# A change to a kernel

A Trainium2 kernel in raw Bass. Each change is traced through the code before it is run; then its result is given, and at the end why.

## The inputs

From the reference program:

~~~python
D_MODEL = 1024
BATCH = 1
SEQ = 512
DEPTH = 2
HEAD_DIM = 64
Q_BLOCK = 128
EPS = 1e-6
NEG_INF = -1e30
A_HEADS = 8
A_PATTERNS = ((128, 1), (512, 4), (2048, 16))
B_HEADS = 4
B_DK = 64
B_DV = 128
B_GATE_RANK = 16
B_GATE_TAU = 16.0
B_CHUNK = 64
C_HEADS = 8
C_KV_HEADS = 2
C_WINDOW = 128
D_HEADS = 8
D_Q_RANK = 384
D_KV_RANK = 256
D_NOPE = 64
D_ROPE = 32
D_V = 64
ROPE_BASE = 10000.0
D_FF = -(-8 * D_MODEL // (3 * 256)) * 256
L0_IN_SIZES = (A_HEADS * HEAD_DIM, A_HEADS * HEAD_DIM, A_HEADS * HEAD_DIM,
               B_HEADS * B_DK, B_HEADS * B_DK, B_HEADS * B_DV, B_HEADS * B_DV, B_GATE_RANK)
L0_IN = sum(L0_IN_SIZES)
L0_MIX = A_HEADS * HEAD_DIM + B_HEADS * B_DV
L1_IN_SIZES = (C_HEADS * HEAD_DIM, C_KV_HEADS * HEAD_DIM, C_KV_HEADS * HEAD_DIM,
               D_Q_RANK, D_KV_RANK, D_ROPE)
L1_IN = sum(L1_IN_SIZES)
L1_MIX = C_HEADS * HEAD_DIM + D_HEADS * D_V
N_EVEN = (DEPTH + 1) // 2
N_ODD = DEPTH // 2
GRID_W = 64
CTX_LEN = 256
N_MIXERS = 2
def setup_inputs(seed=0):
    out = dict(first_inputs(seed))
    for name, value in second_inputs(seed + 1).items():
        if name != "x":
            out[name + "_2"] = value
    return out
def setup_inputs(seed=0):
    import zlib
    import numpy as np
    out = dict(_drawn_inputs(seed))
    spreads = {}
    factors = {'norm_ffn_post': 3.097,
     'gla_norm': 3.304,
     'mla_q_norm': 8.0,
     'mla_kv_norm': 7.469,
     'ctx_2': 2.899,
     'c_ctx_2': 3.631,
     'norm1_g_2': 2.757,
     'norm2_g_2': 3.103,
     'ga_b_in_2': 8.0,
     'ga_ln_g_2': 8.0,
     'ga_ln_b_2': 8.0,
     'ga_b_s_2': 5.233,
     'ga_b_out_2': 8.0,
     'rw_w1_2': 8.0,
     'rw_w2_2': 8.0,
     'rw_a0_2': 3.274,
     'rw_a1_2': 6.447,
     'rw_a2_2': 6.36,
     'rw_k_k_2': 172.128,
     'rw_k_a_2': 2.945,
     'rw_ln_g_2': 6.78,
     'rw_ln_b_2': 62.059,
     'moe_b_grp_2': 8.0,
     'moe_b_exp_2': 8.0,
     'swa_sinks': 24.155}
    for name, (base, spread) in spreads.items():
        noise = np.random.default_rng([zlib.crc32(name.encode()), seed]).standard_normal(out[name].shape)
        drawn = base * np.exp(spread * noise) if base else spread * noise
        out[name] = jnp.asarray(drawn.astype(out[name].dtype))
    for name, factor in factors.items():
        out[name] = (out[name] * factor).astype(out[name].dtype)
    return out
~~~

## The kernel

This version passes the check below. Parts that the changes do not touch are left out, as marked.

~~~python
import math
from contextlib import ExitStack
import numpy as np
import concourse.bass as bass
from concourse import mybir
F32 = mybir.dt.float32
F32R = mybir.dt.float32r
I32 = mybir.dt.int32
ACT = mybir.ActivationFunctionType
ALU = mybir.AluOpType
AX = mybir.AxisListType
P = 128
D = 1024
SEQ = 512
CTX = 256
ALL = SEQ + CTX
KD = D // P
NT = SEQ // P
NA = ALL // P
BANK = 512
EPS = 1e-6
class Stage:
# ... lines 23 to 29 left out
    def sb(self, name, shape, dt=F32):
        return self.stack.enter_context(self.nc.sbuf_tensor(f"{self.name}_{name}", shape, dt))
    def ps(self, name, shape, dt=F32):
        return self.stack.enter_context(self.nc.psum_tensor(f"{self.name}_{name}", shape, dt))
    def sem(self, name):
        s = self.nc.alloc_semaphore(f"{self.name}_{name}")
        self.sems.append(s)
        return s
    def block(self):
        return self.nc.Block()
# ... lines 40 to 50 left out
    def __init__(self, eng, sem, base=0):
        self.eng, self.sem, self.base, self.n = eng, sem, base, 0
# ... lines 53 to 62 left out
def project(nc, name, hT, n_tok, jobs, const=None, parts=None, mix=None):
# ... lines 64 to 76 left out
        stored, mixed = st.sem("stored"), st.sem("mixed")
# ... lines 78 to 169 left out
            def _(act):
                ends("act", act, nc.scalar, Chain(act, act_step), act_done)
            @block.vector
            def _(dve):
                if mix:
                    h, xx, mu = mix
                    for k in range(len(ks)):
                        nc.vector.scalar_tensor_tensor(out=hT[:, k, :], in0=xx[:, k, :], scalar=mu[:, k:k + 1], in1=h[:, k, :],
                                                       op0=ALU.mult, op1=ALU.add).then_inc(mixed, 1)
                ends("dve", dve, nc.vector, Chain(dve, dve_step), dve_done)
def project_split(nc, name, hT, n_tok, jobs, const=None, parts=None, mix=None):
# ... lines 181 to 184 left out
        w_hi, w_lo = ([st.sb(f"w_{n}{u}", [P, BANK], F32R) for u in range(2)] for n in ("hi", "lo"))
        x_hi, x_lo = ([st.sb(f"x_{n}{u}", [P, hT.shape[2]], F32R) for u in range(2)] for n in ("hi", "lo"))
# ... lines 187 to 192 left out
        stored, mixed = st.sem("stored"), st.sem("mixed")
# ... lines 194 to 262 left out
            def _(pool):
                for t, (c, k) in enumerate(steps):
                    width = jobs[c]["w"].shape[1]
                    pool.wait_ge(w_hi_made, t + 1)
                    nc.gpsimd.tensor_tensor(w_lo[t % 2][:, 0:width], w[t % RAW][:, 0:width], w_hi[t % 2][:, 0:width], ALU.subtract).then_inc(w_lo_made, 1)
# ... lines 268 to 304 left out
def copy_to(dest, columns=None):
    def epi(which, engine, chain, j, n0, ps):
        ps = ps[:, 0:columns or ps.shape[1]]
        if which == "act":
            return engine.activation(dest(j, n0), ps, ACT.Copy)
        return engine.tensor_copy(dest(j, n0), ps)
    return epi
def norm_transpose(nc, name, S, tiles, hT, cols=None, rows=None, h_dram=None, scaled=True, lo=None):
    T = len(tiles)
# ... lines 314 to 413 left out
                def _(sp):
                    for t in range(T):
                        sp.wait_ge(xn_ready, t + 1)
                        sp.dma_start(h_dram[t * P:(t + 1) * P, :], xn[t % 2][:]).then_inc(stored[t % 2], 16)
                    for u in range(min(2, T)):
                        sp.wait_ge(stored[u], 16 * ((T - u + 1) // 2))
def residual_norm(nc, name, S, y, x_tiles, gain_row):
    T = len(x_tiles)
# ... lines 422 to 431 left out
            def _(sp):
                sp.dma_start(row[:], gain_row.partition_broadcast(P)).then_inc(row_loaded, 16)
            @block.scalar
            def _(act):
                steps = Chain(act, act_step)
                for t in range(T):
                    steps.step(nc.scalar.activation(junk[:], y[:, t, :], ACT.Square, accum_out=ss[:, t:t + 1]))
                steps.wait()
                nc.scalar.activation(rms[:], ss[:], ACT.Sqrt, scale=1.0 / D, bias=S.eps6[:, 0:1]).then_inc(rms_ready, 1)
# ... lines 441 to 462 left out
def attention(nc, name, S, qT, kT, v, out, heads, dh, scale, back, group=1, slope0=None, rel=None, extra=None,
              causal=None, sinks=None):
    W = 4 * P
# ... lines 466 to 472 left out
        bias = [st.sb(f"bias{u}", [P, W]) for u in range(2 if causal is None else 1)] * (1 if causal is None else 2)
# ... lines 474 to 630 left out
A_PATTERNS = ((128, 1), (512, 4), (2048, 16))
# ... lines 632 to 634 left out
    count = sum(((delta >= 0) & (delta <= w) & (delta % d == 0)).astype(np.int64) for w, d in A_PATTERNS)
# ... lines 636 to 645 left out
B_HEADS, B_DK, B_DV, B_CHUNK = 4, 64, 128, 64
# ... lines 647 to 654 left out
            def _(act):
                steps = Chain(act, act_step)
                steps.step(nc.scalar.activation(t1[:], zf, ACT.Abs))
                steps.step(nc.scalar.activation(t1[:], t1[:], ACT.Exp, scale=-1.0))
                steps.step(nc.scalar.activation(t1[:], t1[:], ACT.Ln, bias=S.ones[:, 0:1]))
            @block.vector
            def _(dve):
                steps = Chain(dve, dve_step)
                steps.step(nc.vector.tensor_scalar(t2[:], zf, 0.0, 1.0 / 16, ALU.min, ALU.mult))
                dve.wait_ge(act_step, 3)
                steps.step(nc.vector.scalar_tensor_tensor(out=t1[:], in0=t1[:], scalar=-1.0 / 16, in1=t2[:], op0=ALU.mult, op1=ALU.add))
            @block.sync
            def _(sp):
                sp.wait_ge(dve_step, 2)
                sp.dma_start(log_a.rearrange("(t p) c -> p t c", p=P), t1[:].rearrange("p (t c) -> p t c", t=NT)).then_inc(stored, 16)
                sp.wait_ge(stored, 16)
# ... lines 671 to 682 left out
        o, gate = st.sb("o", [P, NT, B_DV]), st.sb("gate", [P, NT, B_DV])
# ... lines 684 to 693 left out
        A, V = 12, 20
# ... lines 695 to 818 left out
def swiglu_up(nc, name, h_hi, h_lo, w_gate_up, guT, cond, ada_w, ada, spare):
    AC = ada_w.shape[1] // (FT + 2)
    assert AC * (FT + 2) == ada_w.shape[1]
    with Stage(nc, name) as st:
        w = st.sb("w", [P, 2, KD, P])
        w_hi, w_lo = ([st.sb(f"w_{n}{u}", [P, 2, KD, P], F32R) for u in range(2)] for n in ("hi", "lo"))
# ... lines 825 to 835 left out
        with st.block() as block:
# ... lines 837 to 871 left out
            def _(pool):
                with pool.Fori(0, FT // 2) as i:
                    for u in range(2):
                        for g in range(2):
                            pool.wait_ge(hi_made, 4 * i + 2 * u + g + 1)
                            nc.gpsimd.tensor_tensor(w_lo[u][:, g], w[:, g], w_hi[u][:, g], ALU.subtract).then_inc(lo_made, 1)
            @block.scalar
            def _(act):
# ... lines 880 to 884 left out
                def gate(s, u):
# ... lines 886 to 897 left out
            def _(dve):
                dve.sem_inc(multiplied, AHEAD)
                def ada_terms(c, u, k0):
                    dve.wait_ge(ada_loaded[u], 16 * k0 + 16)
                    for n in range(TERMS):
                        k, which = n // 2, n % 2
                        dst, src = ada[:, which, bass.ds(c * AC, AC)], ada_buf[u][:, k, :]
# ... lines 905 to 921 left out
D_HEADS, D_NOPE, D_ROPE = 8, 64, 32
# ... lines 923 to 929 left out
def mla_heads(nc, name, S, q, kv, k_rope, cos, sin, qT_d, kT_d, v_d):
    half = D_ROPE // 2
    HQ = D_NOPE + D_ROPE
    with Stage(nc, name) as st:
# ... lines 934 to 948 left out
        with st.block() as block:
            @block.sync
            def _(sp):
# ... lines 952 to 955 left out
                for g in range(G):
                    sp.wait_ge(emptied[g % 2], g // 2 + 1)
                    dst = qT_d if g < D_HEADS else kT_d
# ... lines 959 to 963 left out
            def _(pool):
                for t in range(NT):
                    nc.gpsimd.tensor_copy(kk[:, t, :, 0:D_NOPE], kv4[:, t, :, 0:D_NOPE]).then_inc(pool_step, 1)
# ... lines 967 to 1000 left out
            def _(act):
                for g in range(0, G, 2):
                    empty("act", nc.scalar, act, g)
# ... lines 1004 to 1019 left out
            def _(sp):
                for dst, src in pairs:
                    sp.dma_start(dst, src).then_inc(loaded, 16)
                sp.wait_ge(loaded, 16 * len(pairs))
def gated_ffn(nc, name, S, x_tiles, hT, gcol, post_row, w_gate_up, w_down, ada_w, modulate):
    with ExitStack() as mem:
        guT = mem.enter_context(nc.sbuf_tensor(name + "_guT", [P, FT, SEQ], F32))
        with ExitStack() as mem2:
            h_hi, h_lo = (mem2.enter_context(nc.sbuf_tensor(f"{name}_h_{n}", [P, KD, SEQ], F32R)) for n in ("hi", "lo"))
            norm_transpose(nc, name + "n", S, x_tiles, h_hi, cols=[(gcol, None)] * NT, lo=h_lo)
            ada = mem2.enter_context(nc.sbuf_tensor(name + "_ada", [P, 2, N_MOD * D], F32))
# ... lines 1031 to 1047 left out
def dram(nc, name, shape, dt=F32):
    return nc.dram_tensor(name, shape, dt, kind="Internal").ap()
FIRST_COLS = (("norm_mix_pre", 2 * KD), ("norm_ffn_pre", 2 * KD), ("mla_q_norm", 3), ("mla_kv_norm", 2))
def first_block(nc, S, a, x_tiles, hT, mods):
# ... lines 1052 to 1056 left out
    mixed = dram(nc, "mixed0", [SEQ, D])
    norm_transpose(nc, "n0", S, x_tiles, hT, cols=[(c["norm_mix_pre"][:, 0:KD], None)] * NT)
# ... lines 1059 to 1062 left out
    with ExitStack() as mem:
        def sb(n, shape):
            return mem.enter_context(nc.sbuf_tensor(n, shape, F32))
# ... lines 1066 to 1069 left out
        jobs = [dict(w=w[:, 512 * n:512 * n + 512], mode="F", epi=copy_to(lambda j, n0, n=n: qka[:, 4 * n + j, :]),
                     stores=[(qk_a[8 * n:8 * n + 8].rearrange(two, u=2), qka[:, 4 * n:4 * n + 4])]) for n in range(2)]
# ... lines 1072 to 1091 left out
    with ExitStack() as mem:
        def sb(n, shape):
            return mem.enter_context(nc.sbuf_tensor(n, shape, F32))
# ... lines 1095 to 1132 left out
E_GROUPS, E_PER, N_EXP, HID = 4, 8, 32, 512
def modulation(nc, name, S, ada, bias_cols, gcol, cols, mods):
    N = N_MOD * KD
    with Stage(nc, name) as st:
        sums = st.sb("sums", [P, 2, N])
        rows = [st.sb(f"rows{w}", [N, P]) for w in range(2)]
        p_sum = [st.ps(f"p_sum{w}", [P, N]) for w in range(2)]
        p_row = [st.ps(f"p_row{w}", [N, P]) for w in range(2)]
        summed, biased, turned, copied, dve_step, stored = (st.sem(n) for n in ("summed", "biased", "turned", "copied", "dve_step", "stored"))
# ... lines 1142 to 1163 left out
            def _(act):
                for w in range(2):
                    act.wait_ge(turned, w + 1)
                    nc.scalar.activation(rows[w][:], p_row[w][:], ACT.Copy).then_inc(copied, 1)
            @block.sync
            def _(sp):
                for w in range(2):
                    sp.wait_ge(copied, w + 1)
                    sp.dma_start(mods[w].rearrange("(k p) -> k p", p=P), rows[w][:]).then_inc(stored, 16)
                sp.wait_ge(stored, 32)
# ... lines 1174 to 1179 left out
            def _(sp):
                sp.dma_start(g[:], g_row.partition_broadcast(P)).then_inc(loaded, 16)
                for w in range(len(out)):
                    sp.dma_start(out[w][0], mods[w, 4 * D:5 * D].partition_broadcast(P)).then_inc(loaded, 16)
                    sp.dma_start(out[w][1], mods[w, 3 * D:4 * D].partition_broadcast(P)).then_inc(loaded, 16)
                sp.wait_ge(loaded, 16 * (1 + 2 * len(out)))
            @block.vector
            def _(dve):
                steps = Chain(dve, dve_step)
                dve.wait_ge(loaded, 16 * (1 + 2 * len(out)))
                for w in range(len(out)):
                    steps.mark(nc.vector.scalar_tensor_tensor(out=out[w][0], in0=out[w][0], scalar=1.0, in1=g[:], op0=ALU.add, op1=ALU.mult))
                steps.wait()
def gated_residual(x_tile, gate_row, tmp):
    def epi(which, engine, chain, j, n0, ps):
        chain.step(engine.tensor_tensor(tmp[:, j % 2], ps, gate_row(j), ALU.mult))
        return engine.tensor_tensor(x_tile(j), x_tile(j), tmp[:, j % 2], ALU.add)
    return epi
def spatial_gate(nc, name, S, uT, v, ln_cols, w_sT, b_s):
    gain, shift = ln_cols
    with Stage(nc, name) as st:
# ... lines 1201 to 1208 left out
        normed, mixed, emptied, gated = st.sem("normed"), st.sem("mixed"), st.sem("emptied"), st.sem("gated")
        dve_step, var_ready, rms_ready, scale_ready = st.sem("dve_step"), st.sem("var_ready"), st.sem("rms_ready"), st.sem("scale_ready")
        nb = W_GMLP // BANK
        with st.block() as block:
            @block.sync
            def _(sp):
                sp.dma_start(ws[:], w_sT).then_inc(ws_loaded, 16)
                sp.dma_start(offset[:], b_s.partition_broadcast(P)).then_inc(bs_loaded, 16)
            @block.vector
            def _(dve):
# ... lines 1219 to 1243 left out
                def gate(t):
# ... lines 1245 to 1261 left out
            def _(act):
                for t in range(NA):
                    act.wait_ge(var_ready, t + 1)
                    nc.scalar.activation(rms[:], mv[:, 1:2], ACT.Sqrt, bias=S.eps[:, 1:2]).then_inc(rms_ready, 1)
                    act.wait_ge(scale_ready, t + 1)
                    nc.scalar.activation(v[:, t, :], v[:, t, :], ACT.Identity, scale=rstd[:, t % 2:t % 2 + 1],
                                         bias=centre[:, t % 2:t % 2 + 1]).then_inc(normed, 1)
            @block.gpsimd
            def _(pool):
                for t in range(NA):
                    for q in range(4):
                        n = 4 * t + q
                        pool.wait_ge(emptied, n + 5)
                        u = uT[:, 4 * q:4 * q + 4, t * P:(t + 1) * P]
                        nc.gpsimd.tensor_tensor(u, u, gates[n % 4][:], ALU.mult).then_inc(gated, 1)
# ... lines 1277 to 1295 left out
RING = 6
def route(nc, name, S, logits, T, spill_pairs, a, dest, weight, table, experts, y):
    n_pairs = BASE_PAIRS + spill_pairs
    n_spill = 2 * spill_pairs
    M = 2 * T - 1
    with Stage(nc, name) as st:
        def sb(n, shape, dt=F32):
            return st.sb(n, shape, dt)
        rank4, rank8 = sb("rank4", [P, 4]), sb("rank8", [P, 8])
        before, column = sb("before", [P, P]), sb("column", [P, 1])
# ... lines 1306 to 1313 left out
        first = sb("first", [P, T])
# ... lines 1315 to 1317 left out
        steps_of, base, spill = sb("steps", [P, M]), sb("base", [P, N_EXP]), sb("spill", [P, N_EXP])
# ... lines 1319 to 1365 left out
            def _(act):
                act.wait_ge(shifted, 1)
                nc.scalar.activation(ge[:], gd[:], ACT.Exp).then_inc(exp_ready, 1)
                act.wait_ge(differed, 1)
                nc.scalar.activation(ediff[:], diff[:], ACT.Exp).then_inc(exp_ready, 1)
# ... lines 1371 to 1450 left out
            def _(sp):
                for s in range(RING):
                    for half in range(2):
                        sp.dma_start(ring[:, s, half], slot_source(s, half, w_gu, w_d)).then_inc(slot_loaded[s], 16)
def experts_run(nc, name, S, spill_pairs, table, experts, h, w_gu, w_d, y, ring, slot_loaded):
# ... lines 1456 to 1459 left out
    with Stage(nc, name) as st:
        erow = st.sb("experts", [1, n_spill + 1], I32)
        rows = st.sb("rows", [P, 1], I32)
        xg, xT = st.sb("xg", [P, D]), st.sb("xT", [P, KD, P])
        sg, act_in = st.sb("gate", [P, HID]), st.sb("gated", [P, HID])
# ... lines 1465 to 1480 left out
        with st.block() as block:
# ... lines 1482 to 1576 left out
            def _(act):
                spilled = spilled_pairs(act)
                act.sem_inc(y_copied[0], 1)
                def pair(i):
# ... lines 1581 to 1589 left out
                    nc.scalar.activation(yo[:, 0:BANK], p_y[0][:], ACT.Copy).then_inc(y_copied[0], 1)
# ... lines 1591 to 1596 left out
            def _(dve):
                spilled = spilled_pairs(dve)
                dve.sem_inc(gated, 1)
                dve.sem_inc(y_copied[1], 1)
                def pair(i):
# ... lines 1602 to 1608 left out
                    nc.vector.tensor_copy(yo[:, BANK:D], p_y[1][:]).then_inc(y_copied[1], 1)
# ... lines 1610 to 1616 left out
    T = len(tiles)
# ... lines 1618 to 1624 left out
            def _(sp):
                for w, (_, gate_row) in enumerate(streams):
                    sp.dma_start(row[w][:], gate_row.partition_broadcast(P)).then_inc(loaded, 16)
# ... lines 1628 to 1657 left out
def moe(nc, name, S, a, layer, streams, hT, mods):
    tiles = [(t, w) for ts, w in streams for t in ts]
    T = len(tiles)
# ... lines 1661 to 1668 left out
    with ExitStack() as mem:
        def sb(n, shape, dt=F32):
            return mem.enter_context(nc.sbuf_tensor(f"{name}_{n}", shape, dt))
        dest, weight = sb("dest", [P, 2, T], I32), sb("weight", [P, 2, T])
        with ExitStack() as mem1:
            ring = mem1.enter_context(nc.sbuf_tensor(f"{name}_ring", [P, RING, 2, 2, D], F32))
            first_weights(nc, name + "w", ring, slot_loaded, w_gu, w_d)
            with ExitStack() as mem2:
                rows = [[mem2.enter_context(nc.sbuf_tensor(f"{name}_row{w}{n}", [P, D], F32)) for n in range(2)] for w in range(len(streams))]
# ... lines 1678 to 1688 left out
        S.fetched = S.pool_sems[layer][3:5]
        combine(nc, name + "c", S, [(ts, mods[w, 5 * D:6 * D]) for ts, w in streams], dest, weight, y)
def gmlp(nc, S, a, x_tiles, c_tiles, hT, mods):
    with ExitStack() as mem:
        def sb(n, shape):
            return mem.enter_context(nc.sbuf_tensor("gm_" + n, shape, F32))
# ... lines 1695 to 1701 left out
                def epi(which, engine, chain, j, n0, ps):
                    f = 4 * c + j
                    return engine.activation(uT[:, f, n0:n0 + ps.shape[1]], ps, ACT.Gelu, bias=bias_u[:, f:f + 1])
                return epi
            def epi_v(c):
                def epi(which, engine, chain, j, n0, ps):
                    return engine.activation(v[:, j, c * BANK:(c + 1) * BANK], ps, ACT.Gelu)
# ... lines 1709 to 1716 left out
        W = BANK
# ... lines 1718 to 1727 left out
def second_block_a(nc, S, a, x_tiles, c_tiles, hT, mods):
    cols = S.mod_cols[0]
# ... lines 1730 to 1751 left out
HEADS, HK = 16, 64
# ... lines 1753 to 1755 left out
GRID = 64
LEVELS = 5
LOG_DECAY = -math.exp(-0.5)
def token_shift(nc, name, hT, xx):
    rows = SEQ // GRID
# ... lines 1761 to 1790 left out
def backward(x):
    return x.rearrange("p (c t) -> p c t", t=CH)[:, ::-1, :]
def chunked(x):
    return x.rearrange("p (c t) -> p c t", t=CH)
def rwkv_scan(nc, name, S, a, kF, rF, sgF, aF, vS, yS, bS):
# ... lines 1796 to 1807 left out
    with Stage(nc, name) as st:
        sb = st.sb
# ... lines 1810 to 1813 left out
        cols_all = sb("cols", [P, HEADS, 4])
# ... lines 1815 to 1827 left out
        T = sb("T", [P, STEPS, CH])
# ... lines 1829 to 1849 left out
        lo, hi = slice(0, HK), slice(HK, P)
# ... lines 1851 to 1865 left out
        def cols(h, c):
            return cols_all[:, h, c:c + 1]
        LAST = HEADS - 1
        with st.block() as block:
            @block.sync
            def _(sp):
                for dst, src in ((masks, a["rw_masks"]), (join, a["rw_join"]), (eye, a["rw_eye"]), (keep, a["rw_keep"]),
                                 (cols_all, a["rw_cols"].rearrange("h p c -> p h c"))):
                    sp.dma_start(dst[:], src).then_inc(s["const_loaded"], 16)
                def load(h):
                    hs = slice(h * HK, h * HK + HK)
                    for z, rows in ((0, lo), (1, hi)):
                        for dst, src in ((k2, kF), (r2, rF), (sg, sgF), (aa, aF)):
                            sp.dma_start(dst[rows, :], src[z][hs, :]).then_inc(s["loaded"], 16)
                def load_v(h):
                    for z, rows in ((0, lo), (1, hi)):
                        sp.dma_start(vs[h % 2][rows, :, :], vS[z].rearrange("s t c -> t s c")[:, :, h * HK:h * HK + HK]).then_inc(v_loaded[h % 2], 16)
                def store(d, src, h, sem):
                    for z, rows in ((0, lo), (1, hi)):
                        sp.dma_start(d[z].rearrange("(c t) n -> t c n", t=CH)[:, :, h * HK:h * HK + HK], src[rows, :, :]).then_inc(sem, 16)
# ... lines 1886 to 1942 left out
            def _(act):
                A = nc.scalar.activation
                def walk_x(w, j):
                    act.wait_ge(s["x_ready"], w * STEPS + j + 1)
                    A(X[:], x_psum, ACT.Copy).then_inc(s["x_copied"], 1)
                def walk_sa(w, j):
                    act.wait_ge(s["sa_ready"], w * STEPS + j + 1)
                    A(SA[:], sa_psum, ACT.Copy).then_inc(s["sa_copied"], 1)
                def exps(*of):
                    for dst, rows, src, sign in of:
                        A(dst[rows, :], src[rows, :], ACT.Exp, scale=sign).then_inc(s["exp_ready"], 1)
                def factor_part(h, slot):
                    if slot == 0:
                        act.wait_ge(s["loaded"], h * 16 * LOADS + 16 * LOADS)
                        A(lw[:], sg[:], ACT.Copy, scale=LOG_DECAY).then_inc(s["lw_ready"], 1)
                        A(sq[:], k2[:], ACT.Square, scale=cols(h, 0)).then_inc(s["sq_ready"], 1)
                    if slot == 2:
                        act.wait_ge(s["ss_ready"], h + 1)
                        A(nrm[:], ss_bank, ACT.Sqrt, bias=S.eps[:, 3:4]).then_inc(s["nrm_ready"], 1)
                    if slot == 5:
                        act.wait_ge(s["g_ready"], h + 1)
                        A(em[:], cs(L)[:, :, CH - 1], ACT.Exp, scale=0.5).then_inc(s["exp_ready"], 1)
# ... lines 1965 to 1970 left out
                def body(h, walk, ahead):
                    u = h % 2
                    for g in range(NG):
# ... lines 1974 to 1977 left out
                        for n, dst in enumerate((bT[u], kT[u])):
                            act.wait_ge(s["tr_ready"], h * 2 * NG + 2 * g + n + 1)
                            A(dst[:, g4, :], quad(tr_bank[n]), ACT.Copy).then_inc(s["tr_copied"], 1)
                        act.wait_ge(s["t0_ready"], h * NG + g + 1)
                        A(T[:, g4, :], quad(t0_bank), ACT.Copy).then_inc(s["t0_copied"], 1)
                    def copy_z(n):
# ... lines 1984 to 1986 left out
                        A(Z[n % 2][:], quad(z_bank[n % 2]), ACT.Copy).then_inc(s["z_copied"], 1)
# ... lines 1988 to 2004 left out
            def _(dve):
# ... lines 2006 to 2019 left out
                def factor_part(c, h, slot):
# ... lines 2021 to 2039 left out
                    if slot in (8, 9):
                        dve.wait_ge(s["rb_ready"], 2 * h + slot - 7)
                        part = slice((slot - 8) * H2, (slot - 7) * H2)
                        V.scalar_tensor_tensor(out=kk[:, part], in0=k2[:, part], scalar=cols(h, 0), in1=rb_bank, op0=ALU.mult, op1=ALU.mult).then_inc(s["kk_made"], 1)
# ... lines 2044 to 2062 left out
                def body(h, walk, ahead):
# ... lines 2064 to 2087 left out
                    V.tensor_tensor(yb[:], vs[u][:, CSTEPS:, :], bon[:].rearrange("p (c o) -> p c o", o=1).broadcast_to([P, lat, HK]), ALU.mult).then_inc(s["bonus_done"], 1)
# ... lines 2089 to 2259 left out
def rwkv_join(nc, name, S, a, yS, bS, gate, out):
    with Stage(nc, name) as st:
        y = [[st.sb(f"y{n}{u}", [P, D]) for n in range(4)] for u in range(2)]
        gain, shift = st.sb("gain", [P, D]), st.sb("shift", [P, D])
        g = [st.sb(f"gate{u}", [P, D]) for u in range(2)]
# ... lines 2265 to 2268 left out
        pool_step, summed, bonus_ready = st.sem("pool_step"), st.sem("summed"), st.sem("bonus_ready")
        def hv(x):
            return x[:].rearrange("p (h c) -> p h c", c=HK)
        def per_head(x):
            return x[:].rearrange("p (h o) -> p h o", o=1).broadcast_to([P, HEADS, HK])
        SV = 7
        with st.block() as block:
            @block.sync
            def _(sp):
                sp.dma_start(gain[:], a["rw_ln_g_2"].partition_broadcast(P)).then_inc(const_loaded, 16)
                sp.dma_start(shift[:], a["rw_ln_b_2"].partition_broadcast(P)).then_inc(const_loaded, 16)
                for t in range(NT):
                    if t >= 2:
                        sp.wait_ge(dve_step, SV * (t - 1))
                    rows = slice(t * P, (t + 1) * P)
                    for n, src in ((0, yS[0]), (2, bS[0])):
                        sp.dma_start(y[t % 2][n][:], src[rows, :]).then_inc(loaded[t % 2], 16)
# ... lines 2286 to 2289 left out
                    sp.dma_start(g[t % 2][:], gate[rows, :]).then_inc(loaded[t % 2], 16)
            @block.scalar
            def _(act):
                for t in range(NT):
                    act.wait_ge(centred, t + 1)
                    nc.scalar.activation(sq[:], y[t % 2][0][:], ACT.Square).then_inc(squared, 1)
                    act.wait_ge(var_ready, t + 1)
                    nc.scalar.activation(rms[:], var[:], ACT.Sqrt, scale=1.0 / HK, bias=S.eps[:, 2:3]).then_inc(rms_ready, 1)
            @block.gpsimd
            def _(pool):
                pool.wait_ge(const_loaded, 32)
                c = Chain(pool, pool_step)
                for t in range(NT):
                    y0, y1, b0, b1 = y[t % 2]
                    pool.wait_ge(loaded[t % 2], 112 * (t // 2 + 1))
                    nc.gpsimd.tensor_tensor(y0[:], y0[:], y1[:], ALU.add).then_inc(summed, 1)
# ... lines 2306 to 2308 left out
            def _(dve):
                V = nc.vector
                dve.wait_ge(const_loaded, 32)
                for t in range(NT):
# ... lines 2313 to 2315 left out
                    dve.wait_ge(summed, t + 1)
                    c.step(V.tensor_reduce(mean[:], hv(y0), AX.X, ALU.add))
                    c.step(V.tensor_scalar(mean[:], mean[:], 1.0 / HK, None, ALU.mult))
# ... lines 2319 to 2321 left out
                    dve.wait_ge(rms_ready, t + 1)
                    c.step(V.reciprocal(rms[:], rms[:]))
                    c.step(V.tensor_tensor(hv(y0), hv(y0), per_head(rms), ALU.mult))
                    c.step(V.tensor_tensor(y0[:], y0[:], gain[:], ALU.mult))
                    dve.wait_ge(bonus_ready, t + 1)
                    c.step(V.tensor_tensor(y0[:], y0[:], b0[:], ALU.add))
                    c.step(V.tensor_tensor(out[:, t, :], y0[:], g[t % 2][:], ALU.mult))
                    while c.n < SV:
# ... lines 2330 to 2335 stand in the diff
    at = 0
    for n, w in RW_COLS:
        c[n] = S.rw_cols[:, at:at + w]
        at += w
    cols = S.mod_cols[1]
    norm_transpose(nc, "sn1", S, c_tiles + x_tiles, hT, cols=[cols[1]] * (NA - NT) + [cols[0]] * NT)
    kF, sgF, aF = ([dram(nc, f"rw_{n}{z}", [D, ALL]) for z in range(2)] for n in ("k", "sg", "a"))
    rF = [dram(nc, f"rw_r{z}", [D, SEQ]) for z in range(2)]
    vS = [dram(nc, f"rw_v{z}", [STEPS, CH, D]) for z in range(2)]
    yS, bS = ([dram(nc, f"rw_{n}{z}", [SEQ, D]) for z in range(2)] for n in ("y", "bon"))
    gate = dram(nc, "rw_gate", [SEQ, D])
    parts = ((0, CTX), (CTX, SEQ))
# ... lines 2348 to 2354 stand in the diff
        def both_orders(fwd, bwd, lead):
            def epi(which, engine, chain, j, n0, ps):
                w = ps.shape[1]
                o = slice(n0 - lead, n0 - lead + w)
                copy = (lambda d, s_: engine.activation(d, s_, ACT.Copy)) if which == "act" else engine.tensor_copy
                copy(fwd(j)[:, o], ps)
                return copy(backward(bwd(j)[:, o]), chunked(ps))
            return epi
        def rows(t, q):
            return t.rearrange(fdram, p=P)[:, 4 * q:4 * q + 4, :]
        with ExitStack() as m2:
            f, b = (m2.enter_context(nc.sbuf_tensor(f"rw_rf{z}", [P, KD, SEQ], F32)) for z in range(2))
            project_split(nc, "rp0", mix, SEQ, [dict(w=a["rw_wr_2"][:, q * BANK:(q + 1) * BANK], mode="F",
                                              epi=both_orders(lambda j, q=q: f[:, 4 * q + j, :], lambda j, q=q: b[:, 4 * q + j, :], CTX),
                                              stores=[(rows(d, q), x[:, 4 * q:4 * q + 4]) for d, x in zip(rF, (f, b))]) for q in range(2)],
                    parts=parts[1:], mix=mixed(0))
        with ExitStack() as m2:
            f, b = (m2.enter_context(nc.sbuf_tensor(f"rw_kf{z}", [P, KD, ALL], F32)) for z in range(2))
            project_split(nc, "rp2", mix, ALL, [dict(w=a["rw_wk_2"][:, q * BANK:(q + 1) * BANK], mode="F",
                                              epi=both_orders(lambda j, q=q: f[:, 4 * q + j, :], lambda j, q=q: b[:, 4 * q + j, :], 0),
                                              stores=[(rows(d, q), x[:, 4 * q:4 * q + 4]) for d, x in zip(kF, (f, b))]) for q in range(2)],
                    parts=parts, mix=mixed(2))
        with ExitStack() as m2:
            v = m2.enter_context(nc.sbuf_tensor("rw_vt", [P, NA, D], F32))
            def v_stores(o):
                out = [(vS[0].rearrange("(q s) t c -> (s t) q c", s=2)[:, :, o], v[:, :, o])]
                for j in range(STEPS):
                    step = CSTEPS - 1 - j if j < CSTEPS else STEPS - 1 - (j - CSTEPS)
                    out.append((vS[1][step][:, o], v[CH * (j % 2):CH * (j % 2) + CH, j // 2, o]))
                return out
# ... lines 2385 to 2420 stand in the diff
    with ExitStack() as mem:
        o = mem.enter_context(nc.sbuf_tensor("rw_o", [P, NT, D], F32))
        row = mem.enter_context(nc.sbuf_tensor("rw_gaterow", [P, D], F32))
        tmp = mem.enter_context(nc.sbuf_tensor("rw_tmp", [P, 2, BANK], F32))
        rwkv_join(nc, "rwj", S, a, yS, bS, gate, o)
        load_all(nc, "rwl", [(row[:], mods[0, 2 * D:3 * D].partition_broadcast(P))])
        norm_transpose(nc, "rwt", S, [o[:, t, :] for t in range(NT)], hT, scaled=False)
        project_split(nc, "rwo", hT[:, :, 0:SEQ], SEQ, [dict(w=a["rw_wo_2"][:, q * BANK:(q + 1) * BANK], mode="T", eng="dve",
                                         epi=gated_residual(lambda j, q=q: x_tiles[j][:, q * BANK:(q + 1) * BANK], lambda j, q=q: row[:, q * BANK:(q + 1) * BANK], tmp)) for q in range(2)])
    return hT
def final_norm(nc, S, x_tiles, gain, out):
    T = len(x_tiles)
    with Stage(nc, "fin") as st:
# ... lines 2434 to 2438 left out
        with st.block() as block:
            @block.sync
            def _(sp):
                sp.dma_start(row[:], gain.partition_broadcast(P)).then_inc(row_loaded, 16)
                for t in range(T):
                    sp.wait_ge(scaled, t + 1)
                    sp.dma_start(out[t * P:(t + 1) * P, :], y[:, t, :]).then_inc(stored, 16)
                sp.wait_ge(stored, 16 * T)
            @block.scalar
            def _(act):
                steps = Chain(act, act_step)
                for t in range(T):
                    steps.step(nc.scalar.activation(junk[:], x_tiles[t], ACT.Square, accum_out=ss[:, t:t + 1]))
                nc.scalar.activation(rms[:], ss[:], ACT.Sqrt, scale=1.0 / D, bias=S.eps6[:, 0:1]).then_inc(rms_ready, 1)
            @block.vector
            def _(dve):
                steps = Chain(dve, dve_step)
                dve.wait_ge(rms_ready, 1)
                steps.step(nc.vector.reciprocal(rstd[:], rms[:]))
                dve.wait_ge(row_loaded, 16)
                for t in range(T):
                    nc.vector.scalar_tensor_tensor(out=y[:, t, :], in0=x_tiles[t], scalar=rstd[:, t:t + 1], in1=row[:], op0=ALU.mult, op1=ALU.mult).then_inc(scaled, 1)
def second_block_b(nc, S, a, x_tiles, c_tiles, hT, mods, out):
    hT = rwkv(nc, S, a, x_tiles, c_tiles, hT, mods[1])
    moe(nc, "moe1", S, a, 1, ((x_tiles, 0),), hT, mods[1])
# ... lines 2464 to 2471 stand in the diff
    return out
def network(nc, a, out):
    Stage.zeroed = []
    S = Shared()
    with ExitStack() as mem:
        def sb(n, shape):
            return mem.enter_context(nc.sbuf_tensor(n, shape, F32))
        S.ring_sems = [[nc.alloc_semaphore(f"slot_loaded{l}{n}") for n in range(RING)] for l in range(2)]
        S.pool_sems = [[nc.alloc_semaphore(f"pool_dma{l}{n}") for n in range(7)] for l in range(2)]
        S.ident, S.ones, S.eps = sb("identity", [P, P]), sb("ones", [P, P]), sb("epsilons", [P, 4])
        S.eps6 = S.eps[:, 0:1]
        S.first_cols, S.second_cols, S.rw_cols = sb("first_columns", [P, 37]), sb("second_columns", [P, 64]), sb("rwkv_columns", [P, 88])
        mod_cols = sb("mod_columns", [P, 2, 4, KD])
        S.mod_cols = [[(mod_cols[:, l, 0], mod_cols[:, l, 1]), (mod_cols[:, l, 2], mod_cols[:, l, 3])] for l in range(2)]
        S.ada_cols, S.cond = sb("ada_columns", [P, 2, N_MOD * KD]), sb("condition", [P, KD, 2])
        S.rw_norm1 = S.rw_cols[:, 10 * KD:11 * KD]
        x = sb("x", [P, NT, D])
        hT_mem = ExitStack()
        taken = []
        def take_hT():
            taken.append(1)
            return hT_mem.enter_context(nc.sbuf_tensor(f"hT{len(taken)}", [P, KD, ALL], F32))
        S.take_hT, S.free_hT = take_hT, hT_mem.close
# ... lines 2495 to 2498 left out
        with Stage(nc, "cond") as st:
# ... lines 2500 to 2502 left out
                def _(act):
                    nc.scalar.activation(S.cond[:], S.cond[:], ACT.Silu).then_inc(done, 1)
                    act.wait_ge(done, 1)
        x_tiles = [x[:, t, :] for t in range(NT)]
        with ExitStack() as first:
            first_block(nc, S, a, x_tiles, first.enter_context(nc.sbuf_tensor("first_hT", [P, KD, SEQ], F32)), mods)
        xc = hT_mem.enter_context(nc.sbuf_tensor("xc", [P, NA - NT, D], F32))
        c_tiles = [xc[:, t, :] for t in range(NA - NT)]
        hT = take_hT()
# ... lines 2512 to 2514 left out
        hT_mem.close()
def kernel(**inputs):
# ... lines 2517 to 2524 left out
    a = {n: nc.dram_tensor(f"in_{n}_dram", v.shape, mybir.dt.from_np(v.dtype), kind="ExternalInput").ap() for n, v in arrays.items()}
    out = nc.dram_tensor("out_0_dram", (1, SEQ, D), F32, kind="ExternalOutput").ap()
# ... lines 2527 to 2529 left out
~~~

## The check

Each version is built for the chip and then run in the instruction-level simulator with its race detector on. The run must end, and the outputs must be finite and agree with the reference within bounds. A version can fail by a data race, a semaphore race, a deadlock, NaN or inf, wrong values, a read of memory that it has not written, or a refusal by the build. The simulator fills memory that was never written with NaN and refuses most reads of bytes that still belong to an earlier tile.

## Change 1, to the kernel above

~~~diff
--- before.py
+++ after.py
@@ -2330,6 +2330,140 @@
                         c.mark(V.nop())
                     c.wait()
                     assert c.n == SV, c.n
+def rwkv_gates(nc, name, S, a, hT, xx, c, sgF, aF, gate):
+    RK = 160
+    MIX, RING = 4, 4
+    LOW = ("w", "a", "g")
+    MU = {"w": 1, "a": 4, "g": 5}
+    with Stage(nc, name) as st:
+        first = {n: st.sb(f"first_{n}", [P, KD, w]) for n, w in (("w", P), ("a", P), ("g", RK))}
+        second = {n: st.sb(f"second_{n}", [P, D]) for n in ("w", "a")}
+        second_g = st.sb("second_g", [P, 2, D])
+        mix = [st.sb(f"mix{n}", [P, ALL]) for n in range(MIX)]
+        low = {n: st.sb(f"low_{n}", [P, ALL]) for n in ("w", "a")}
+        low_g = st.sb("low_g", [P, 2, SEQ])
+        f = [[st.sb(f"f{z}{n}", [P, 2, ALL]) for n in range(2)] for z in range(2)]
+        gt = st.sb("gt", [P, NT, D])
+        ring = [st.ps(f"ring{n}", [P, 2 * BANK]) for n in range(RING)]
+        first_loaded = {n: st.sem(f"first_loaded_{n}") for n in LOW}
+        second_loaded = {n: st.sem(f"second_loaded_{n}") for n in LOW}
+        mixed, mix_used, low_summed, low_ready = (st.sem(n) for n in ("mixed", "mix_used", "low_summed", "low_ready"))
+        low_ready = {n: st.sem(f"low_ready_{n}") for n in LOW}
+        summed, squashed, copied = st.sem("summed"), st.sem("squashed"), st.sem("copied")
+        f_stored, g_stored = st.sem("f_stored"), st.sem("g_stored")
+        lo, hi = slice(0, HK), slice(HK, P)
+        LEAD = BANK - CTX
+        slots = [("w", d, z) for d in range(KD) for z in range(2)]
+        slots += [("g", j, q) for j in range(NT) for q in range(2)]
+        slots += [("a", d, z) for d in range(KD) for z in range(2)]
+        by_act = [k != "g" for k, _, _ in slots]
+        def read_of(s):
+            return ("act", sum(by_act[:s + 1])) if by_act[s] else ("dve", s + 1 - sum(by_act[:s + 1]))
+        with st.block() as block:
+            @block.sync
+            def _(sp):
+                for n, src in (("w", "rw_w1_2"), ("a", "rw_a1_2"), ("g", "rw_g1_2")):
+                    sp.dma_start(first[n][:], a[src].rearrange("(k p) n -> p k n", p=P)).then_inc(first_loaded[n], 16)
+                for n, src in (("w", "rw_w2_2"), ("a", "rw_a2_2")):
+                    sp.dma_start(second[n][:], a[src]).then_inc(second_loaded[n], 16)
+                sp.dma_start(second_g[:, 0, :], a["rw_g2_2"][0:P, :]).then_inc(second_loaded["g"], 16)
+                sp.dma_start(second_g[0:RK - P, 1, :], a["rw_g2_2"][P:RK, :]).then_inc(second_loaded["g"], 16)
+                def store_f(which, dst):
+                    for d in range(0, KD, 2):
+                        n = which * (KD // 2) + d // 2
+                        sp.wait_ge(squashed, 4 * n + 4)
+                        for z in range(2):
+                            sp.dma_start(dst[z].rearrange("(k p) t -> p k t", p=P)[:, d:d + 2, :], f[z][n % 2][:]).then_inc(f_stored, 16)
+                store_f(0, sgF)
+                sp.wait_ge(copied, 2 * NT)
+                sp.dma_start(gate.rearrange("(t p) c -> p t c", p=P), gt[:]).then_inc(g_stored, 16)
+                store_f(1, aF)
+                sp.wait_ge(g_stored, 16)
+                sp.wait_ge(f_stored, 16 * 2 * KD)
+            @block.vector
+            def _(dve):
+                for i, n in enumerate(LOW):
+                    o = slice(CTX if n == "g" else 0, ALL)
+                    for k in range(KD):
+                        m = i * KD + k
+                        if m >= MIX:
+                            dve.wait_ge(mix_used, m - MIX + 1)
+                        mu = c["mu"][:, MU[n] * KD + k:MU[n] * KD + k + 1]
+                        nc.vector.scalar_tensor_tensor(out=mix[m % MIX][:, o], in0=xx[:, k, o], scalar=mu, in1=hT[:, k, o],
+                                                       op0=ALU.mult, op1=ALU.add).then_inc(mixed, 1)
+                    if i == 1:
+                        dve.wait_ge(low_summed, 2)
+                        nc.vector.tensor_copy(low["a"][:], ring[1][:, LEAD:]).then_inc(low_ready["a"], 1)
+                for s, (kind, j, q) in enumerate(slots):
+                    if kind == "g":
+                        dve.wait_ge(summed, s + 1)
+                        nc.vector.tensor_copy(gt[:, j, q * BANK:(q + 1) * BANK], ring[s % RING][:, 0:BANK]).then_inc(copied, 1)
+            @block.scalar
+            def _(act):
+                A = nc.scalar.activation
+                act.wait_ge(low_summed, 1)
+                A(low["w"][:], ring[0][:, LEAD:], ACT.Tanh).then_inc(low_ready["w"], 1)
+                act.wait_ge(low_summed, 3)
+                A(low_g[:, 0, :], ring[2][:, 0:BANK], ACT.Sigmoid)
+                A(low_g[0:RK - P, 1, :], ring[2][0:RK - P, BANK:], ACT.Sigmoid).then_inc(low_ready["g"], 1)
+                for s, (kind, d, z) in enumerate(slots):
+                    if kind == "g":
+                        continue
+                    n = (kind == "a") * (KD // 2) + d // 2
+                    if n >= 2 and d % 2 == 0 and z == 0:
+                        act.wait_ge(f_stored, 32 * (n - 1))
+                    act.wait_ge(summed, s + 1)
+                    base = c["w0" if kind == "w" else "a0"][:, z * KD + d:z * KD + d + 1]
+                    dst, ps = f[z][n % 2][:, d % 2, :], ring[s % RING]
+                    if z == 0:
+                        A(dst, ps[:, LEAD:], ACT.Sigmoid, bias=base).then_inc(squashed, 1)
+                    else:
+                        A(backward(dst[:, 0:CTX]), chunked(ps[:, LEAD:BANK]), ACT.Sigmoid, bias=base)
+                        A(backward(dst[:, CTX:]), chunked(ps[:, BANK:]), ACT.Sigmoid, bias=base).then_inc(squashed, 1)
+            @block.tensor
+            def _(pe):
+                for i, n in enumerate(LOW):
+                    pe.wait_ge(first_loaded[n], 16)
+                    for k in range(KD):
+                        m = i * KD + k
+                        pe.wait_ge(mixed, m + 1)
+                        x, flags = mix[m % MIX], dict(start=(k == 0), stop=(k == KD - 1))
+                        if n == "g":
+                            nc.tensor.matmul(ring[i][:, 0:BANK], first[n][:, k, 0:P], x[:, CTX:], **flags)
+                            mm = nc.tensor.matmul(ring[i][0:RK - P, BANK:], first[n][:, k, P:RK], x[:, CTX:], **flags)
+                        else:
+                            nc.tensor.matmul(ring[i][:, BANK:], first[n][:, k, :], x[:, CTX:], **flags)
+                            mm = nc.tensor.matmul(ring[i][:, LEAD:BANK], first[n][:, k, :], x[:, 0:CTX], **flags)
+                        mm.then_inc(mix_used, 1)
+                    pe.wait_ge(mix_used, (i + 1) * KD)
+                    pe.sem_inc(low_summed, 1)
+                def free(s):
+                    if s >= RING:
+                        which, count = read_of(s - RING)
+                        pe.wait_ge(squashed if which == "act" else copied, count)
+                for s, (kind, d, z) in enumerate(slots):
+                    if s in (0, 2 * KD, 2 * KD + 2 * NT):
+                        pe.wait_ge(low_ready[kind], 1)
+                        pe.wait_ge(second_loaded[kind], 32 if kind == "g" else 16)
+                    if s == 0:
+                        pe.wait_ge(low_ready["a"], 1)
+                        pe.wait_ge(low_ready["g"], 1)
+                    if kind == "g":
+                        free(s)
+                        rows = slice(d * P, (d + 1) * P)
+                        cols = slice(z * BANK, (z + 1) * BANK)
+                        nc.tensor.matmul(ring[s % RING][:, 0:BANK], low_g[:, 0, rows], second_g[:, 0, cols], start=True, stop=False)
+                        nc.tensor.matmul(ring[s % RING][:, 0:BANK], low_g[0:RK - P, 1, rows], second_g[0:RK - P, 1, cols],
+                                         start=False, stop=True).then_inc(summed, 1)
+                    elif z == 0:
+                        free(s)
+                        free(s + 1)
+                        for o in (slice(0, CTX), slice(CTX, ALL)):
+                            for u, r in enumerate((lo, hi)):
+                                mm = nc.tensor.matmul(ring[(s + u) % RING][:, LEAD + o.start:LEAD + o.stop], second[kind][r, d * P:(d + 1) * P],
+                                                      low[kind][r, o], start=True, stop=True)
+                                if o.start:
+                                    mm.then_inc(summed, 1)
 RW_COLS = (("mu", 6 * KD), ("w0", 2 * KD), ("a0", 2 * KD), ("norm1", KD))
 def rwkv(nc, S, a, x_tiles, c_tiles, hT, mods):
     c = {}
@@ -2348,7 +2482,8 @@
     fdram = "(k p) t -> p k t"
     with ExitStack() as mem:
         xx = mem.enter_context(nc.sbuf_tensor("rw_xx", [P, KD, ALL], F32))
-        mix = mem.enter_context(nc.sbuf_tensor("rw_mix", [P, KD, ALL], F32))
+        mix_mem = ExitStack()
+        mix = mix_mem.enter_context(nc.sbuf_tensor("rw_mix", [P, KD, ALL], F32))
         token_shift(nc, "rws", hT, xx)
         def mixed(j):
             return hT, xx, c["mu"][:, j * KD:(j + 1) * KD]
@@ -2385,36 +2520,8 @@
             project_split(nc, "rp3", mix, ALL, [dict(w=a["rw_wv_2"][:, q * BANK:(q + 1) * BANK], mode="T",
                                               epi=copy_to(lambda j, n0, q=q: v[:, j, q * BANK:(q + 1) * BANK]),
                                               stores=v_stores(slice(q * BANK, (q + 1) * BANK))) for q in range(2)], mix=mixed(3))
-        for j, n, func, w1, w2, base, outF in ((1, "w", ACT.Tanh, "rw_w1_2", "rw_w2_2", c["w0"], sgF), (4, "a", ACT.Copy, "rw_a1_2", "rw_a2_2", c["a0"], aF)):
-            with ExitStack() as m2:
-                low = [m2.enter_context(nc.sbuf_tensor(f"rw_low{n}{z}", [HK, 1, ALL], F32)) for z in range(2)]
-                f = [m2.enter_context(nc.sbuf_tensor(f"rw_out{n}{z}", [P, KD, ALL], F32)) for z in range(2)]
-                def squash(z, func=func):
-                    def epi(which, engine, chain, j, n0, ps):
-                        return engine.activation(low[z][:, 0, n0:n0 + ps.shape[1]], ps, func)
-                    return epi
-                def sigmoid(z, q, base=base):
-                    def epi(which, engine, chain, j, n0, ps):
-                        d = 4 * q + j
-                        o = slice(n0, n0 + ps.shape[1])
-                        bias = base[:, z * KD + d:z * KD + d + 1]
-                        if z == 0:
-                            return engine.activation(f[0][:, d, o], ps, ACT.Sigmoid, bias=bias)
-                        return engine.activation(backward(f[1][:, d, o]), chunked(ps), ACT.Sigmoid, bias=bias)
-                    return epi
-                project(nc, f"rl{n}", mix, ALL, [dict(w=a[w1][z], mode="F", eng="act", epi=squash(z)) for z in range(2)], parts=parts, mix=mixed(j))
-                project(nc, f"ro{n}", low[0], ALL, [dict(w=a[w2][z][:, q * BANK:(q + 1) * BANK], x=low[z], mode="F", eng="act", epi=sigmoid(z, q),
-                                                        stores=[(rows(outF[z], q), f[z][:, 4 * q:4 * q + 4])]) for z in range(2) for q in range(2)], parts=parts)
-        with ExitStack() as m2:
-            low = m2.enter_context(nc.sbuf_tensor("rw_glow", [P, 2, SEQ], F32))
-            g = m2.enter_context(nc.sbuf_tensor("rw_gt", [P, NT, D], F32))
-            def squash_g(which, engine, chain, j, n0, ps):
-                return engine.activation(low[0:ps.shape[0], j, 0:SEQ], ps, ACT.Sigmoid)
-            project(nc, "rg1", mix, SEQ, [dict(w=a["rw_g1_2"], mode="F", eng="act", epi=squash_g)], parts=parts[1:], mix=mixed(5))
-            project(nc, "rg2", low, SEQ, [dict(w=a["rw_g2_2"][:, q * BANK:(q + 1) * BANK], mode="T",
-                                              epi=copy_to(lambda j, n0, q=q: g[:, j, q * BANK:(q + 1) * BANK]),
-                                              stores=[(gate.rearrange("(t p) c -> p t c", p=P)[:, :, q * BANK:(q + 1) * BANK], g[:, :, q * BANK:(q + 1) * BANK])])
-                                         for q in range(2)])
+        mix_mem.close()
+        rwkv_gates(nc, "rg", S, a, hT, xx, c, sgF, aF, gate)
     S.free_hT()
     rwkv_scan(nc, "scan", S, a, kF, rF, sgF, aF, vS, yS, bS)
     hT = S.take_hT()
@@ -2464,8 +2571,12 @@
     final_norm(nc, S, x_tiles, a["final_g_2"], out)
 def rwkv_layout(inp):
     g = lambda n: np.asarray(inp[n])
-    out = {n: np.ascontiguousarray(g(n)[0]) for n in ("rw_wr_2", "rw_wk_2", "rw_wv_2", "rw_wo_2", "rw_w1_2", "rw_w2_2", "rw_a1_2", "rw_a2_2", "rw_g1_2", "rw_g2_2", "rw_ln_g_2", "rw_ln_b_2")}
+    out = {n: np.ascontiguousarray(g(n)[0]) for n in ("rw_wr_2", "rw_wk_2", "rw_wv_2", "rw_wo_2", "rw_g1_2", "rw_g2_2", "rw_ln_g_2", "rw_ln_b_2")}
     out["final_g_2"] = np.ascontiguousarray(g("final_g_2"))
+    for n in ("rw_w1_2", "rw_a1_2"):
+        out[n] = np.ascontiguousarray(np.concatenate([g(n)[0, 0], g(n)[0, 1]], 1))
+    for n in ("rw_w2_2", "rw_a2_2"):
+        out[n] = np.ascontiguousarray(np.concatenate([g(n)[0, 0], g(n)[0, 1]], 0))
     out["rwkv_cols"] = np.concatenate([columns(g("rw_mu_2")), columns(g("rw_w0_2")), columns(g("rw_a0_2")), columns(g("norm1_g_2")[1])], 1)
     per = np.stack([g("rw_k_k_2")[0].reshape(HEADS, HK), g("rw_k_a_2")[0].reshape(HEADS, HK), g("rw_r_k_2")[0], g("rw_r_k_2")[0]], 2)
     out["rw_cols"] = np.ascontiguousarray(np.concatenate([per, per], 1))
~~~

### Trace

1. Hunks in order.
 - Hunk 1 adds `rwkv_gates`: SBUF tiles `first`, `second`, `second_g`, four `mix`, `low`, `low_g`, four `f`, `gt`; PSUM `ring`, 4 x [128, 1024] fp32; semaphores for loads, `mixed`, `mix_used`, `low_summed`, `low_ready`, `summed`, `squashed`, `copied`, `f_stored`, `g_stored`.
 - Hunk 2 puts `rw_mix` on its own stack `mix_mem`.
 - Hunk 3 removes the six low-rank `project` calls, closes `mix_mem`, and calls `rwkv_gates`.
 - Hunk 4 concatenates w1/a1 along columns and w2/a2 along rows.

2. Space. `ring` takes 4 x 4 KiB = 16 KiB of PSUM, all eight banks, two per slot. The new SBUF tiles take 13 (`first`) + 8 + 8 (`second`, `second_g`) + 12 (`mix`) + 6 (`low`) + 4 (`low_g`) + 24 (`f`) + 16 (`gt`) = 91 KiB. Beside them stand `x` 16, `xc` 8, `hT` 24, `rw_xx` 24 and a few KiB of columns. That is near 167 KiB, well under about 208. `rw_mix` is the last tensor taken on its stack, so closing it early keeps the stack order.

3. Weights and values. The old code used `a[w1][z]` with [D, 64] per z; the new one places z=0 in columns 0:64 and z=1 in 64:128, matching `first` with width P. `second` rows 0:64 hold z=0, 64:128 z=1, and the matmul takes `second[kind][r, ...]` with `low[kind][r, o]`, both starting at partition 0 or 64. `MU` 1, 4, 5 equals the old `mixed(1)`, `mixed(4)`, `mixed(5)`. Tanh, copy and sigmoid are kept per kind. Values close. The width 160 of g1 rests on an input whose definition is left out.

4. Low phase, first trips. DVE writes `mix[0..3]`; at m=4 it waits `mix_used` >= 1, which the second matmul on m=0 raises. Can the first matmul of that pair still be reading? The Trainium skill on the tensor engine states that matmuls complete in program order, so no. The middle trip m=12 waits 9; the last, m=23, waits 20. For g, DVE writes columns 256:768 and PE reads `x[:, CTX:]`, the same range.

5. Low phase PSUM. LEAD = 512 - 256 = 256. For w, `ring[0][:, 512:]` and `ring[0][:, 256:512]` lie in different banks, so the two open groups do not clear one another. For g, `ring[2][:, 0:512]` and `ring[2][0:32, 512:]` also use separate banks. PE waits for its own `mix_used` at 8, 16, 24 before `sem_inc(low_summed)`, so the increment follows completion. DVE copies ring 1 after `low_summed` 2, while PE writes ring 2 only: no bank conflict. DVE has issued all 16 mixes before that wait, so no cycle forms. `low_ready["g"]` is raised by the second activation; ACT is strict FIFO and the first is ahead of it.

6. Slot phase. Slots 0..15 are w, 16..23 g, 24..39 a. At s=0 PE waits all three `low_ready`, so rings 0 to 2 have been read. The pair (0,1) writes rings 0 and 1. The `lo` and `hi` row tiles always write different ring entries, hence different banks, within a pair. `if o.start` is true for slice(256, 768), so `summed` goes to s+1 and then s+2, after both halves of each slot. Free at s=4 waits `squashed` >= 1 and >= 2. At s=20, `read_of(16)` gives dve, 17 - 16 = 1. At s=28, `read_of(24)` gives act, 17. At s=39, `read_of(35)` gives act, 28. All agree with one increment per slot.

7. Activations. z=0 reads 768 columns over two banks; the Trainium skill's advanced details page allows one instruction to read several PSUM banks. z=1 writes through `backward` separately for 0:256 and 256:768, as the old parts did. Only the second raises `squashed`, with the first ahead of it in the FIFO.

8. Stores of f. SP runs:
 `sp.wait_ge(squashed, 4 * n + 4)` then two `sp.dma_start(... f[z][n % 2][:]).then_inc(f_stored, 16)`.
 ACT reuses the buffer under `act.wait_ge(f_stored, 32 * (n - 1))`.
 Question: does 32(n-1) mean that stores 0..n-2 have finished?
 Take n=2, slot 8. ACT has completed slots 0..7, so `squashed` can be 8. Store 0 (two DMAs) was let go at 4. Store 1 (two more) is let go at 8 and needs nothing from ACT after that. ACT then waits `f_stored` >= 32. Four DMAs of 16 may be in flight on that one semaphore.

9. Does anything order store 1 behind store 0? SP has no wait on `f_stored` inside `store_f`; its only one is the final `16 * 2 * KD` = 256. ACT's wait comes before its slot 8 write, but store 1 does not depend on slot 8. The Trainium skill's DMA page says completion is not FIFO per issuing engine, and that two DMAs in flight sharing one semaphore let the later one's increments fill the earlier one's count; it asks for one semaphore per in-flight slot. So 32 can be met by one DMA of store 0 plus one of store 1, or by store 1's pair. ACT would then overwrite `f[0][0]` or `f[1][0]` while store 0 is still reading it.

10. The same holds later. At n=3 the wait is 64, with stores 1 and 2 in flight. At n=4 it is 96, with store 3 free to go at `squashed` 16. At n=7 it is 192, with store 6 let go at 28. By contrast `norm_transpose` gives its two buffers separate semaphores, `stored[t % 2]`, whose waits cannot be filled by the other buffer's DMA.

11. Remaining places. `second_loaded["g"]` carries two DMAs, but its only wait is for the total 32, unambiguous. `gt` is stored after `copied` reaches 8 = 2·NT. n=6 waits 160, which needs store 4, which SP reaches after the gate store; DVE's g copies wait on PE, and PE's g slots need nothing from ACT past slot 15, which comes before the n=6 wait, so there is no cycle. `second_g[32:, 1]` is neither written nor read. The final waits cover f and g.

12. Weighing. Values, space, PSUM banks and the deadlock checks close. What stays open is `f_stored`: from n=2 on, the wait can be met by different DMA increments and the order is missing on every build, whichever schedule occurs. It is met first at slot 8. The consequence would be an overwrite during a DMA read, but the ambiguous wait itself comes first, so a semaphore race is the expected report. A data race on `f` is the second candidate.

Verdict before the run: it fails with a semaphore race (chance of passing: 17 in 100).

### Result

The version failed with a semaphore race.

~~~text
SemaphoreRace: Activation (I-18579) waits for semaphore $131 rg_f_stored >= 32, which can be met by SP (I-18460) (incremented it to 16), SP (I-18461) (incremented it to 32) and also by SP (I-18463) (incremented it to 48), SP (I-18464) (incremented it to 64): on hardware the wait may pass after either.
~~~

## Trying a fix

Trace steps 8 and 9 found this fault: Activation I-18579 is the n=2 wait for `f_stored` >= 32, SP I-18460 and I-18461 are store 0's DMAs, and SP I-18463 and I-18464 are store 1's. The repair needs one semaphore per `f` buffer parity.

~~~diff
--- before.py
+++ after.py
@@ -2351,5 +2351,5 @@
         low_ready = {n: st.sem(f"low_ready_{n}") for n in LOW}
         summed, squashed, copied = st.sem("summed"), st.sem("squashed"), st.sem("copied")
-        f_stored, g_stored = st.sem("f_stored"), st.sem("g_stored")
+        f_stored, g_stored = [st.sem(f"f_stored{u}") for u in range(2)], st.sem("g_stored")
         lo, hi = slice(0, HK), slice(HK, P)
         LEAD = BANK - CTX
@@ -2374,5 +2374,5 @@
                         sp.wait_ge(squashed, 4 * n + 4)
                         for z in range(2):
-                            sp.dma_start(dst[z].rearrange("(k p) t -> p k t", p=P)[:, d:d + 2, :], f[z][n % 2][:]).then_inc(f_stored, 16)
+                            sp.dma_start(dst[z].rearrange("(k p) t -> p k t", p=P)[:, d:d + 2, :], f[z][n % 2][:]).then_inc(f_stored[n % 2], 16)
                 store_f(0, sgF)
                 sp.wait_ge(copied, 2 * NT)
@@ -2380,5 +2380,6 @@
                 store_f(1, aF)
                 sp.wait_ge(g_stored, 16)
-                sp.wait_ge(f_stored, 16 * 2 * KD)
+                for u in range(2):
+                    sp.wait_ge(f_stored[u], 16 * KD)
             @block.vector
             def _(dve):
@@ -2412,5 +2413,5 @@
                     n = (kind == "a") * (KD // 2) + d // 2
                     if n >= 2 and d % 2 == 0 and z == 0:
-                        act.wait_ge(f_stored, 32 * (n - 1))
+                        act.wait_ge(f_stored[n % 2], 32 * (n // 2))
                     act.wait_ge(summed, s + 1)
                     base = c["w0" if kind == "w" else "a0"][:, z * KD + d:z * KD + d + 1]
~~~

Before buffer use n, its semaphore has exactly n // 2 earlier stores of 32 each, and store n is released by `squashed` only after that wait. Each parity ends with four stores, 128 = 16 * KD. The patch needs one more semaphore and no memory. The remaining risk is a fault that the first stop hid, in the later slots, the scan or the values; the traced counts speak against one in `rwkv_gates`. Chance of passing: 88 in 100.

The patched version passed the check.

The run confirms that the patched order and counts pass; the patched version was not run on a chip. The patch cures the fault: each reuse wait counts its own parity, and SP's stores still overlap. "The repair needs one semaphore per `f` buffer parity" is too strict: an SP wait on `f_stored` between stores would also give the order, at the cost of overlap. The `low_ready` semaphore replaced on the next line remains unused.

## Why change 1 failed

For a wait for at least a count, an increment that it did not count is safe when ordered after the wait or after the increments that the wait counted. The next store's DMAs were ordered after neither. The Trainium skill's DMA page adds that completion is not FIFO per issuing engine. By that page a chip is exposed too (not run). Before the change each `f[z]` spanned all `KD` groups, so within one pass of the loop over `w` and `a` no store's buffer was reused.

The trace in hindsight. The forecast was right, and steps 8 and 9 decided it. Step 3 left the width 160 of g1 to an input not printed; the patched version keeps `RK = 160`, which settles that in the simulator. The space, PSUM and deadlock closings of steps 2, 5, 6 and 11 also stand in the patched version. The second candidate, the overwrite of `f` during a DMA read, is the consequence of the same wait, and the patched version does not have it.

To carry over. When several DMAs raise one semaphore, check at each wait for part of the total whether a DMA that the wait does not count is ordered after the wait or after the increments that it counts. If it is ordered after neither, the count does not say which DMA has finished, and a buffer must not be reused on it.
